# A change to a kernel

A Trainium2 kernel in raw Bass. Each change is traced through the code before it is run; then its result is given, and at the end why.

## The inputs

From the reference program:

~~~python
D_MODEL = 1024
BATCH = 1
SEQ = 1024
DEPTH = 1
CHUNK = 64
HEAD_DIM = 64
A_Q_HEADS = 8
A_KV_HEADS = 2
A_GROUP = A_Q_HEADS // A_KV_HEADS
WINDOW = 128
WIN_CHUNKS = WINDOW // CHUNK
KEY_SPAN = WIN_CHUNKS * CHUNK
B_HEADS = 4
B_V_DIM = 2 * HEAD_DIM
Q_BLOCK = 128
D_FF = 4 * D_MODEL
PLE_DIM = 256
NUM_BUCKETS = 32
MAX_DISTANCE = 128
N_BIAS_HEADS = A_Q_HEADS + B_HEADS
A_Q_W = A_Q_HEADS * HEAD_DIM
A_KV_W = A_KV_HEADS * HEAD_DIM
B_QK_W = B_HEADS * 2 * HEAD_DIM
B_V_W = B_HEADS * B_V_DIM
IN_W = A_Q_W + 2 * A_KV_W + 2 * B_QK_W + B_V_W
MIX_W = A_Q_W + B_V_W
EPS = 1e-6
kernel_name = "hybrid_swa_sink_diffattn_block"
_drawn_inputs = setup_inputs
def setup_inputs(seed: int = 0) -> dict:
    key = jax.random.key(seed)
    ks = jax.random.split(key, 20)
    f32 = jnp.float32
    nrm = lambda k, shape, s: jax.random.normal(k, shape, f32) * s
    gain = lambda k, shape: 1.0 + 0.05 * jax.random.normal(k, shape, f32)
    return {
        "x": nrm(ks[0], (BATCH, SEQ, D_MODEL), 1.0),
        "p": nrm(ks[1], (DEPTH, BATCH, SEQ, PLE_DIM), 1.0),
        "attn_norm_g": gain(ks[2], (DEPTH, D_MODEL)),
        "w_in": nrm(ks[3], (DEPTH, D_MODEL, IN_W), D_MODEL ** -0.5),
        "rel_bias": nrm(ks[4], (NUM_BUCKETS, N_BIAS_HEADS), 0.5),
        "sinks": nrm(ks[5], (DEPTH, A_Q_HEADS), 1.0),
        "lam_q1": nrm(ks[6], (DEPTH, HEAD_DIM), 0.1),
        "lam_k1": nrm(ks[7], (DEPTH, HEAD_DIM), 0.1),
        "lam_q2": nrm(ks[8], (DEPTH, HEAD_DIM), 0.1),
        "lam_k2": nrm(ks[9], (DEPTH, HEAD_DIM), 0.1),
        "subln_g": gain(ks[10], (DEPTH, B_V_DIM)),
        "w_out": nrm(ks[11], (DEPTH, MIX_W, D_MODEL), MIX_W ** -0.5),
        "mlp_norm_g": gain(ks[12], (DEPTH, D_MODEL)),
        "w_up": nrm(ks[13], (DEPTH, D_MODEL, D_FF), D_MODEL ** -0.5),
        "w_down": nrm(ks[14], (DEPTH, D_FF, D_MODEL), D_FF ** -0.5),
        "ple_norm_g": gain(ks[15], (DEPTH, D_MODEL)),
        "w_ple_gate": nrm(ks[16], (DEPTH, D_MODEL, D_MODEL), D_MODEL ** -0.5),
        "w_ple_proj": nrm(ks[17], (DEPTH, PLE_DIM, D_MODEL), PLE_DIM ** -0.5),
        "final_norm_g": gain(ks[18], (D_MODEL,)),
    }
def setup_inputs(seed=0):
    import zlib
    import numpy as np
    out = dict(_drawn_inputs(seed))
    spreads = {}
    factors = {'sinks': 8.0, 'lam_q1': 104.816, 'lam_k2': 101.248, 'ple_norm_g': 23.09, 'lam_k1': 2.943}
    for name, (base, spread) in spreads.items():
        noise = np.random.default_rng([zlib.crc32(name.encode()), seed]).standard_normal(out[name].shape)
        drawn = base * np.exp(spread * noise) if base else spread * noise
        out[name] = __import__('jax').numpy.asarray(drawn.astype(out[name].dtype))
    for name, factor in factors.items():
        out[name] = (out[name] * factor).astype(out[name].dtype)
    return out
~~~

## The kernel

This version passes the check below. Parts that the changes do not touch are left out, as marked.

~~~python
from contextlib import ExitStack
import numpy as np
import concourse.bass as bass
from concourse import mybir
ALU = mybir.AluOpType
ACT = mybir.ActivationFunctionType
F32 = mybir.dt.float32
F32R = mybir.dt.float32r
AX_X = mybir.AxisListType.X
P = 128
T = 1024
D = 1024
DT = D // P
TT = T // P
HALF = T // 2
HD = 64
A_HEADS, B_HEADS = 8, 4
CHUNKS = 8
# ... lines 19 to 25 left out
N_SLOT = 2 * TT
# ... lines 27 to 34 left out
DONE0 = MLP0 - 2
ORDER = (0, 7, 1, 6, 2, 5, 3, 4)
B11, T1, T2, B22, T3, T4, B21 = range(7)
UP = (B11, T1, T2, B21, T3, B22, T4)
STREAMED = (B11, T1, B21, B22, T4)
# ... lines 40 to 75 left out
def pairs_of(c):
    y, x = (1, 0), (3, 2)
    for n in range(c + 1):
        a, third, b, d = (3, 0, 1, 2) if n == 0 else (y[0], y[1], x[0], x[1])
        x, y = (a, d), (third, b)
    return a, b, third, d
# ... lines 82 to 95 left out
def build(nc, x, p, attn_norm_g, w_in, rel_bias, sinks, lam_q1, lam_k1, lam_q2, lam_k2, subln_g, w_out,
          mlp_norm_g, w_up, w_down, ple_norm_g, w_gate, w_ple, final_norm_g, onehot, out):
    ctx = ExitStack()
    with ctx:
# ... lines 100 to 104 left out
        def at(name, shape, dtype, offset):
            return nc.alloc_sbuf_tensor_at(name, shape, dtype, offset=offset)
        def sem(name):
            return ctx.enter_context(nc.semaphore(name))
        KB_ = 1024
        a_u = area(64 * KB_)
        a_h = area(36 * KB_)
        a_z = area(68 * KB_)
        a_ring = area(24 * KB_)
        a_rstd = area(4 * KB_)
        a_acc = area(4 * KB_)
        a_sq = area(4 * KB_)
# ... lines 117 to 123 stand in the diff
        h = at("h", [P, DT * T], F32, a_h)
        k_b = [at(f"k_b{s}", [P, T], F32, a_h + 8 * s * KB_) for s in range(2)]
# ... lines 126 to 142 left out
        at_a = [at("at_a0", [P, T], F32, a_z + 52 * KB_), at("at_a1", [P, T], F32, a_z + 40 * KB_)]
        bias_a = at("bias_a", [P, A_HEADS * 256], F32, a_z + 60 * KB_)
        z_hi = at("z_hi", [P, DT * T], F32R, a_z)
# ... lines 146 to 153 stand in the diff
        p_raw = at("p_raw", [P, TT * PLE], F32, a_z + 52 * KB_)
        pw_raw = at("pw_raw", [P, 4 * P], F32, a_z + 60 * KB_)
        temp = [at("temp0", [P, T], F32, a_z + 64 * KB_), at("temp1", [P, T], F32, a_h + 32 * KB_)]
        y_out = at("y_out", [P, TT * D], F32, a_z)
        w_raw = at("w_raw", [P, 2 * D], F32, a_ring)
        raw_x = [at("raw_x0", [P, D], F32, a_acc), at("raw_x1", [P, D], F32, a_sq)]
# ... lines 160 to 170 left out
        def small(name, n, parts=P):
            return at(name, [parts, n], F32, area((4 * n + 31) // 32 * 32))
# ... lines 173 to 183 left out
        ssq, mean = small("ssq", 8), small("mean", 8)
        ssq_b = small("ssq_b", 16)
        rs8 = small("rs8", 8)
# ... lines 187 to 197 stand in the diff
            return bank((4, 6, 0, 2, 4, 6, 4, 6)[t], 2)
        def keys_b(k):
# ... lines 200 to 218 left out
        blk_done = sem("blk_done")
# ... lines 220 to 235 left out
        mean_ok, pow_ok = sem("mean_ok"), sem("pow_ok")
# ... lines 237 to 250 left out
        a_s, a_r, a_k, a_n, a_m = sem("a_s"), sem("a_r"), sem("a_k"), sem("a_n"), sem("a_m")
        a_e, a_d, a_rd, a_nr = sem("a_e"), sem("a_d"), sem("a_rd"), sem("a_nr")
        a_t, a_at, a_o = sem("a_t"), sem("a_at"), sem("a_o")
        a_hi, a_lo = sem("a_hi"), sem("a_lo")
        h_back, h_back2 = sem("h_back"), sem("h_back2")
# ... lines 256 to 262 stand in the diff
        raw_x_full = [sem("raw_x_full0"), sem("raw_x_full1")]
        up_copied, up_third, up_sum = sem("up_copied"), sem("up_third"), sem("up_sum")
        b11_hi, b21_hi, b12_ok, b22_hi = sem("b11_hi"), sem("b21_hi"), sem("b12_ok"), sem("b22_hi")
        sums_raw, sums_hi, sums_ready = sem("sums_raw"), sem("sums_hi"), sem("sums_ready")
        b11_lo, t_lo, b21_lo, b22_lo = sem("b11_lo"), sem("t_lo"), sem("b21_lo"), sem("b22_lo")
        lo_saved = [sem(f"lo_saved{n}") for n in range(len(STREAMED))]
# ... lines 269 to 286 left out
        def wait_taken(engine, name, half):
            engine.wait_ge(job_free[JOB_BANK[name, half]], JOB_TURN[name, half] + 1)
# ... lines 289 to 305 left out
        def up_product(c, n):
            return stage_block(2 * c, n)
# ... lines 308 to 311 left out
        def a22_slot(g):
            return (g // 2 + g) % 2
# ... lines 314 to 317 left out
        def up_hi_at(x):
            return (B11, B21, B22, T4, T1, T2, T3).index(x) * 2 * T
        def up_lo_at(c, x):
            if x in STREAMED:
                return stream(c, STREAMED.index(x)) % 2 * 2 * T
            return {T2: 2, T3: 3}[x] * 2 * T
        def down_bank(c, n, i):
            a, b, third, d = pairs_of(c)
            pair = ((a, d), (third, b))[n % 2][i // 2]
# ... lines 327 to 332 stand in the diff
        win_v, wout_v, wgate_v = kview(w_in), kview(w_out), kview(w_gate)
        wup_v, wdown_v, wple_v = kview(w_up), kview(w_down), kview(w_ple)
        wout_a = w_out.rearrange("(k p) n -> p k n", p=HD)
        @block.sync
        def _(sp):
            def raw(s):
# ... lines 339 to 377 left out
            for c in range(4):
                h0 = 4 * (c % 2) + 2 * (c // 2)
# ... lines 380 to 422 left out
            def load_part(dst, full, g, kk, cols):
                c = g // 2
                if g % 2 == 0:
                    src = wup_v[:, 4 * kk:4 * kk + 4, c * HALF + cols * 256:c * HALF + (cols + 1) * 256]
                    sp.dma_start(dst.rearrange("p (k m) -> p k m", m=256), src).then_inc(full, 32)
                else:
                    src = wdown_v[:, 4 * c + 2 * kk:4 * c + 2 * kk + 2, cols * HALF:(cols + 1) * HALF]
                    sp.dma_start(dst.rearrange("p (k m) -> p k m", m=HALF), src).then_inc(full, 32)
            def load_a11(g):
                load_part(w_raw[:, 0:D], raw_full[0], g, 0, 0)
            def load_a21(g):
                load_part(w_raw[:, D:2 * D], raw_full[1], g, 0, 1)
# ... lines 435 to 441 stand in the diff
                m = stream(c, i)
                sp.dma_start(up_lo[:, m % 2 * 2 * T:(m % 2 + 1) * 2 * T].bitcast(F32), lo_save[i]).then_inc(lo_in[m % 2], 16)
            for j in range(DT):
# ... lines 445 to 450 stand in the diff
                    sp.wait_ge(b11_lo, 4)
                    save_lo(0, up_lo[:, 0:2 * T])
            sp.wait_ge(lo_done, OUT1 + 7)
# ... lines 454 to 464 stand in the diff
                g = 2 * c
                if c:
                    sp.wait_ge(blk_done, up_product(c, 0) + 1 - DONE0)
                    load_lo(c, 2)
                sp.wait_ge(s_pool, 2 * g + 2)
                sp.wait_ge(s_dve, 2 * g + 2)
# ... lines 471 to 473 left out
                if c:
                    sp.wait_ge(blk_done, up_product(c, 1) + 1 - DONE0)
                    load_lo(c, 3)
                else:
# ... lines 478 to 483 stand in the diff
                sp.wait_ge(blk_done, up_product(c, 3) + 1 - DONE0)
                if c == 0:
                    sp.wait_ge(lo_saved[2], 16)
                    sp.wait_ge(lo_saved[4], 16)
                load_lo(c, 4)
                sp.wait_ge(lo_done, up_product(c, 6) + 1)
                load_a12(g + 1)
                sp.wait_ge(blk_done, up_product(c, 5) + 1 - DONE0)
                if c == 0:
                    for n in (0, 1, 3):
                        sp.wait_ge(lo_saved[n], 16)
# ... lines 495 to 535 left out
            for t in range(TT - 1):
# ... lines 537 to 540 left out
                sp.dma_start(out[0, t * P:(t + 1) * P, :], y_out[:, t * D:(t + 1) * D]).then_inc(y_out_sp, 16)
            sp.wait_ge(y_out_sp, 16 * (TT - 1))
        @block.gpsimd
        def _(pool):
            def split_lo(b, s):
                pool.wait_ge(hi_done, b + 1)
                nc.gpsimd.tensor_tensor(w_lo[:, s * D:(s + 1) * D], w_raw[:, s * D:(s + 1) * D],
                                        w_hi[:, s * D:(s + 1) * D].bitcast(F32), ALU.subtract).then_inc(lo_done, 1)
            nc.gpsimd.memset(ident[:, :], 0.0).then_inc(gpool, 1)
            pool.wait_ge(gpool, 1)
            nc.gpsimd.affine_select(out=ident[:, :], in_=ident[:, :], compare_op=ALU.not_equal, fill=1.0, base=0,
# ... lines 552 to 558 stand in the diff
                                        u_tokens(u_hi, t).bitcast(F32), ALU.subtract).then_inc(x_lo, 1)
            def root(n):
                pool.wait_ge(mean_ok, n)
                nc.gpsimd.tensor_tensor(rs8[:, :], mean[:, :], mhalf[:, :], ALU.pow).then_inc(pow_ok, 1)
# ... lines 563 to 620 left out
            slot = [w_raw[:, 0:D], w_raw[:, D:2 * D]]
            def raw_lo(b, raw):
                s = b % 2
                pool.wait_ge(hi_done, b + 1)
                nc.gpsimd.tensor_tensor(w_lo[:, s * D:(s + 1) * D], raw, w_hi[:, s * D:(s + 1) * D].bitcast(F32),
                                        ALU.subtract).then_inc(lo_done, 1)
            def sum_s2(g):
                pool.wait_ge(s_dve, 2 * g + 1)
                pool.wait_ge(lo_done, stage_block(g, 0) + 1)
                nc.gpsimd.tensor_tensor(slot[0], s_sum[:, :], slot[0], ALU.subtract).then_inc(s_pool, 1)
            def sum_s4(g):
# ... lines 632 to 638 stand in the diff
                    split_lo(OUT1 + j + 2, j % 2)
                elif j == DT - 2:
                    raw_lo(MLP0, slot[0])
# ... lines 642 to 645 left out
            def square(b, j, n, clears):
                pool.wait_ge(ps_free, DT + j + 1)
                pool.wait_ge(sq_ok, DT + n + clears)
                hj = h[:, bass.ds(j * T, T)]
                nc.gpsimd.tensor_tensor(sqt[:, :], hj, hj, ALU.mult).then_inc(sq_t, 1)
                pool.wait_ge(sq_t, DT + n + 1)
                nc.gpsimd.tensor_tensor(acc[:, :], acc[:, :], sqt[:, :], ALU.add).then_inc(sq_ok, 1)
# ... lines 653 to 662 stand in the diff
                    raw_lo(up_product(c, 1), s_sum[:, :])
                raw_lo(up_product(c, 2), slot[0])
                if c:
                    sum_s4(g)
                    raw_lo(up_product(c, 3), a12[:, :])
# ... lines 668 to 674 stand in the diff
                raw_lo(up_product(c, 6), a22[:, :])
                if c == CHUNKS - 1:
                    break
                g += 1
                a22, a12 = raw_x[a22_slot(g)], raw_x[1 - a22_slot(g)]
# ... lines 680 to 722 left out
        def _(act):
# ... lines 724 to 727 left out
            slot = [w_raw[:, 0:D], w_raw[:, D:2 * D]]
# ... lines 729 to 878 left out
            for v in range(N_SLOT):
                step_a(v)
            def gained_piece(x, i, j, half):
# ... lines 882 to 895 stand in the diff
            def first_hi(b, raw):
                s = b % 2
                act.wait_ge(job_done, block_end(b - 2))
                nc.scalar.copy(w_hi[:, s * D:(s + 1) * D], raw).then_inc(hi_done, 1)
            square_half(DT - 1)
            act.wait_ge(a_o, N_SLOT)
            act.wait_ge(sp_lo, 2 * B_HEADS)
            for i in range(4):
                gained_piece(B11, i, i, 0).then_inc(b11_hi, 1)
            early_hi(OUT1 + 2)
            for i in range(4):
                gained_piece(B21, i, i + 4, 0).then_inc(b21_hi, 1)
            for n, j in enumerate(OUT_ORDER):
                if n and n < DT - 2:
                    early_hi(OUT1 + n + 2)
                elif n == DT - 2:
                    act.wait_ge(raw_full[0], raw_count(0))
                    first_hi(MLP0, slot[0])
# ... lines 914 to 940 stand in the diff
                if c:
                    act.wait_ge(dn_free, 32 * (c - 1) + 30)
                    nc.scalar.copy(bank(2 * b, 2), bank(2 * a, 2)).then_inc(up_copied, 1)
                else:
                    nc.scalar.copy(bank(2 * a, 2), bank(2 * b, 2)).then_inc(up_copied, 1)
            def copy_third(c):
                _, _, third, _ = pairs_of(c)
                act.wait_ge(blk_done, up_product(c, 1) + 1 - DONE0)
                nc.scalar.copy(block_raw[RAW[T4]][:, :], bank(2 * third, 2)).then_inc(up_third, 1)
            for c in range(CHUNKS):
                g = 2 * c
                a22, a12 = a22_slot(g), 1 - a22_slot(g)
                last = c == CHUNKS - 1
                if c:
# ... lines 955 to 991 stand in the diff
                                     scale=g_col[:, 16 + e:17 + e]).then_inc(act_hi, 1)
            def square_tile(e):
                act.wait_ge(sq_ok, 2 * DT + 2 + e)
                nc.scalar.activation(sqt[:, :], h[:, e * T:(e + 1) * T], ACT.Square).then_inc(sq_t, 1)
# ... lines 996 to 1054 left out
        def _(pe):
# ... lines 1056 to 1325 left out
            def sums(n, bank_, squares, missing=0):
                pe.wait_ge(sq_ok, (DT + 1) * n + DT - missing)
# ... lines 1328 to 1332 left out
            def step(o, w0, s, xh, xl, first, last, onto=False):
                wh, wl = w_hi[:, s * D + w0:s * D + w0 + P], w_lo[:, s * D + w0:s * D + w0 + P]
                for m, (w, xx) in enumerate(((wh, xh), (wh, xl), (wl, xh))):
                    mm = nc.tensor.matmul(o, w, xx, start=(first and m == 0), stop=(last and m == 2),
                                          skip_group_check=onto)
# ... lines 1338 to 1343 stand in the diff
                    return
                i = STREAMED.index(x)
                m = stream(c, i)
# ... lines 1347 to 1353 stand in the diff
                o = (b if c == 0 else a, third, b, a, b, d, b)[n]
                s = up_product(c, n) % 2
                pe.wait_ge(lo_done, up_product(c, n) + 1)
# ... lines 1357 to 1370 left out
                if 1 in tiles:
                    mm.then_inc(blk_done, 1)
            def products(c, n):
                b = product(c, n)
                x = (B11, T1, T2, B22, T3, T4, B21)[n]
                xh, xl = block_hi[n % 3], block_lo[RAW[x] if n else B11_LO]
                pe.wait_ge(lo_done, b + 1)
# ... lines 1378 to 1384 stand in the diff
                        pe.wait_ge(dn_free, 32 * c + 16 + 2 * i + 2)
                    for kk in range(2):
                        mm = step(down_bank(c, n, i), kk * HALF + i * P, b % 2, xh[:, half_of(kk)], xl[:, half_of(kk)],
                                  n in (0, 1, 5, 6) and kk == 0, kk == 1, n in (2, 3, 4))
                    mm.then_inc(p_done if i < 3 else blk_done, 1)
            def last_tile(e, row, halves, kks=range(2)):
                b = product(CHUNKS - 1, e // 2)
                hi = ((block_hi[0], block_hi[2]), (block_lo[RAW[T1]], block_hi[1]))[row]
                lo = ((block_lo[B11_LO], block_lo[B12_RAW]), (block_lo[RAW[B21]], block_lo[RAW[B22]]))[row]
                for half in halves:
                    for kk in kks:
                        k = 2 * row + kk
                        mm = step(bank(2 * (e % 4) + half), k * 2 * P + e % 2 * P, b % 2, hi[half][:, half_of(kk)],
                                  lo[half][:, half_of(kk)], k == 0, k == 3)
                return mm
# ... lines 1400 to 1405 stand in the diff
                        spread(2, 4)
                        up_products(c, n, range(1, 2))
                    else:
                        up_products(c, n)
                if c < CHUNKS - 1:
                    for n in range(7):
                        products(c, n)
# ... lines 1413 to 1419 stand in the diff
            for e in range(2):
                last_tile(e, 1, range(1)).then_inc(blk_done if e else p_done, 1)
            for e in range(2, DT):
# ... lines 1423 to 1429 stand in the diff
                last_tile(e, 1, range(2)).then_inc(blk_done if e % 2 else p_done, 1)
# ... lines 1431 to 1501 left out
        def _(dve):
# ... lines 1503 to 1623 left out
            def lo_a(v):
                j0 = 2 * (v % 2)
                hi, lo = u_tokens(u_hi, v // 2, j0, j0 + 2), u_tokens(u_lo, v // 2, j0, j0 + 2)
# ... lines 1627 to 1741 left out
            def gained_lo(j, g0, n):
                dve.wait_ge(act_hi, n + 1)
                nc.vector.scalar_tensor_tensor(out=z_lo[:, bass.ds(j * T, T)], in0=h[:, bass.ds(j * T, T)],
                                               scalar=g_col[:, bass.ds(g0 + j, 1)],
                                               in1=z_hi[:, bass.ds(j * T, T)].bitcast(F32), op0=ALU.mult,
                                               op1=ALU.subtract).then_inc(act_ok, 1)
# ... lines 1748 to 1752 left out
            def gained_rest(x, i, j, half, out_at, hi_ok, n, out_ok):
                o = up_hi_at(x) + i * HALF
                dve.wait_ge(hi_ok, n)
                nc.vector.scalar_tensor_tensor(out=up_lo[:, out_at:out_at + HALF],
# ... lines 1757 to 1789 stand in the diff
                dve.wait_ge(raw_full[1], raw_count(g))
                dve.wait_ge(raw_x_full[x], 32 * (g + 1))
                if g:
                    dve.wait_ge(lo_done, stage_block(g - 1, 5 if g % 2 else 3) + 1)
                nc.vector.tensor_tensor(s_sum[:, :], w_raw[:, D:2 * D], raw_x[x][:, :], ALU.add).then_inc(s_dve, 1)
            def sum_s3(g):
                dve.wait_ge(s_pool, 2 * g + 1)
                dve.wait_ge(s_dve, 2 * g + 1)
                nc.vector.tensor_tensor(w_raw[:, D:2 * D], raw_x[a22_slot(g)][:, :], w_raw[:, 0:D],
                                        ALU.subtract).then_inc(s_dve, 1)
            take_out(DT - 1, 0)
            for i in range(4):
# ... lines 1802 to 1814 stand in the diff
                                               scalar=g_col[:, bass.ds(g0 + j, 1)],
                                               in1=z_hi[:, bass.ds(j * T, T)].bitcast(F32), op0=ALU.mult,
                                               op1=ALU.subtract).then_inc(act_ok, 1)
            def first_blocks():
                dve.wait_ge(blk_done, up_product(0, 0) + 1 - DONE0)
                dve.wait_ge(lo_saved[0], 16)
                for i in range(4):
                    gained_rest(B21, i, i + 4, 0, i * HALF, b21_hi, i + 1, b21_lo)
                dve.wait_ge(blk_done, up_product(0, 1) + 1 - DONE0)
                dve.wait_ge(lo_saved[1], 16)
                for i in range(4):
                    gained_rest(B22, i, i + 4, 1, 2 * T + i * HALF, b22_hi, i + 1, b22_lo)
            def plus_third(c, to, n):
                a, b, third, d = pairs_of(c)
                dve.wait_ge(blk_done, up_product(c, n) + 1 - DONE0)
                dve.wait_ge(up_third, c + 1)
                if c:
                    dve.wait_ge(dn_free, 32 * c)
# ... lines 1833 to 1857 stand in the diff
                    if i < 3:
                        dve.wait_ge(p_done, 21 * c + 3 * n + i + 1)
                    else:
                        dve.wait_ge(blk_done, product(c, n) + 1 - DONE0)
# ... lines 1862 to 1866 left out
                    low, high = h[:, i * T:(i + 1) * T], h[:, (i + 4) * T:(i + 5) * T]
                    if n in (0, 6):
                        to = [low[:, half_of(0)]]
                    elif n in (2, 3):
                        to = [low[:, half_of(1)]]
                    elif n == 1:
                        to = [high[:, half_of(1)]]
                    elif n == 5:
                        to = [high[:, half_of(0)]]
                    else:
# ... lines 1877 to 1883 stand in the diff
                last = c == CHUNKS - 1
# ... lines 1885 to 1889 left out
                dve.wait_ge(blk_done, up_product(c, 3) + 1 - DONE0)
# ... lines 1891 to 1895 left out
                plus_third(c, third, 4)
                dve.wait_ge(up_sum, 2 * c + 2)
# ... lines 1898 to 1932 stand in the diff
                gather(c, 4)
                sum_s1(g + 2)
# ... lines 1935 to 2017 left out
~~~

## The check

Each version is built for the chip and then run in the instruction-level simulator with its race detector on. The run must end, and the outputs must be finite and agree with the reference within bounds. A version can fail by a data race, a semaphore race, a deadlock, NaN or inf, wrong values, a read of memory that it has not written, or a refusal by the build. The simulator fills memory that was never written with NaN and refuses most reads of bytes that still belong to an earlier tile.

## Change 1, to the kernel above

~~~diff
--- before.py
+++ after.py
@@ -117,7 +117,6 @@
         u_hi = [at(f"u_hi{r}", [P, DT * HALF], F32R, a_u + 32 * r * KB_) for r in range(2)]
         u_lo = [at(f"u_lo{r}", [P, DT * HALF], F32R, a_u + (32 * r + 16) * KB_) for r in range(2)]
         up_lo = at("up_lo", [P, 4 * 2 * T], F32R, a_u)
-        t_raw = [[at(f"t_raw{x}_{i}", [P, HALF], F32, a_u + (8 * x + 2 * i) * KB_) for i in range(4)] for x in (1, 2, 3)]
         z_lo = at("z_lo", [P, DT * T], F32R, a_u)
         block_lo = [at(f"block_lo{n}", [P, T], F32R, a_u + (32 + 4 * n) * KB_) for n in range(8)]
         block_raw = [at(f"block_raw{n}", [P, T], F32, a_u + (32 + 4 * n) * KB_) for n in range(8)]
@@ -146,8 +145,7 @@
         up_hi = at("up_hi", [P, 7 * 2 * T], F32R, a_z)
         block_hi = [at(f"block_hi{n}", [P, T], F32R, a_z + (56 + 4 * n) * KB_) for n in range(3)]
         t4_lo = at("t4_lo", [P, 2 * T], F32R, a_z + 56 * KB_)
-        t4_raw = [at(f"t4_raw{i}", [P, HALF], F32, a_z + (56 + 2 * i) * KB_) for i in range(4)]
-        b12_raw = [at(f"b12_raw{n}", [P, HALF], F32, a_z + (64 + 2 * n) * KB_) for n in range(2)]
+        first_a12 = at("first_a12", [P, D], F32, a_z + 64 * KB_)
         s_sum = at("s_sum", [P, D], F32, a_h + 32 * KB_)
         ple_hi = at("ple_hi", [P, 2 * T + 4 * P], F32R, a_z + 32 * KB_)
         ple_lo = at("ple_lo", [P, 2 * T + 4 * P], F32R, a_z + 42 * KB_)
@@ -187,11 +185,12 @@
         mean_b = small("mean_b", 8)
         rs_b = small("rs_b", 8)
         mhalf, gb = small("mhalf", 8), small("gb", 1)
-        mone = small("mone", 8)
         assert base[0] <= nc.sbuf_usable_end, base[0] - nc.sbuf_usable_end
         ps = ctx.enter_context(nc.psum_tensor("ps", [P, 8 * 512], F32))
         def bank(b, n=1):
             return ps[:, 512 * b:512 * (b + n)]
+        def b12_bank(i):
+            return bank((2, 3, 2, 5)[i])
         def y_banks(t):
             return bank((0, 4, 2)[t % 3], 2)
         def x_banks(t):
@@ -256,7 +255,6 @@
         act_hi, act_ok = sem("act_hi"), sem("act_ok")
         sq_t, sq_ok = sem("sq_t"), sem("sq_ok")
         z_pos, z_sq = sem("z_pos"), sem("z_sq")
-        mone_ok = sem("mone_ok")
         t_ok, s_dve, s_pool = sem("t_ok"), sem("s_dve"), sem("s_pool")
         op_hi, op_lo = sem("op_hi"), sem("op_lo")
         p_done, dn_free = sem("p_done"), sem("dn_free")
@@ -327,6 +325,9 @@
             return bank(2 * pair + i % 2)
         RAW = {B11: 0, T3: 1, B22: 2, B21: 3, T1: 4, T2: 5, T4: 6}
         B12_RAW, B11_LO = 1, 7
+        T_BANK = {T1: 0, T2: 1, T3: 4, T4: 5}
+        T_ORDER = (T1, T3, T2, T4)
+        r11, r12, r22, r21 = (block_raw[n] for n in (RAW[B11], B12_RAW, RAW[B22], RAW[B21]))
         LAST = 7 * (CHUNKS - 1)
         def kview(w):
             return w.rearrange("(k p) n -> p k n", p=P)
@@ -435,7 +436,8 @@
             def load_a22(g):
                 load_part(raw_x[a22_slot(g)][:, :], raw_x_full[a22_slot(g)], g, 1, 1)
             def load_a12(g):
-                load_part(raw_x[1 - a22_slot(g)][:, :], raw_x_full[1 - a22_slot(g)], g, 1, 0)
+                to = raw_x[1 - a22_slot(g)] if g else first_a12
+                load_part(to[:, :], raw_x_full[1 - a22_slot(g)], g, 1, 0)
             def save_lo(i, src):
                 sp.dma_start(lo_save[i], src.bitcast(F32)).then_inc(lo_saved[i], 16)
             def load_lo(c, i):
@@ -445,6 +447,8 @@
                 load_out(j, 0)
             sp.wait_ge(b_m, 2 * N_UNIT)
             load_a22(0)
+            sp.wait_ge(a_m, N_SLOT)
+            load_a12(0)
             for i, j in enumerate(OUT_ORDER):
                 load_out(j, 1, OUT1 + i)
                 if i == 4:
@@ -454,11 +458,10 @@
             load_a11(0)
             sp.wait_ge(lo_done, OUT1 + 8)
             load_a21(0)
+            sp.wait_ge(t_lo, 13)
+            save_lo(1, up_lo[:, 2 * T:4 * T])
             sp.wait_ge(t_lo, 16)
-            save_lo(1, up_lo[:, 2 * T:4 * T])
             save_lo(4, t4_lo[:, :])
-            sp.wait_ge(sq_ok, 2 * DT + 1)
-            load_a12(0)
             sp.wait_ge(b21_lo, 4)
             save_lo(2, up_lo[:, 0:2 * T])
             for c in range(CHUNKS):
@@ -478,6 +481,8 @@
                     sp.wait_ge(b22_lo, 4)
                     save_lo(3, up_lo[:, 2 * T:4 * T])
                 sp.wait_ge(lo_done, up_product(c, 3) + 1)
+                if c == 0:
+                    sp.wait_ge(sq_ok, 2 * DT + 1)
                 load_a22(g + 1)
                 sp.wait_ge(lo_done, up_product(c, 4) + 1)
                 load_a21(g + 1)
@@ -552,7 +557,6 @@
                                     pattern=[[-1, P]], channel_multiplier=1).then_inc(const_ok, 1)
             nc.gpsimd.memset(ones[:, :], 1.0).then_inc(const_ok, 1)
             nc.gpsimd.memset(mhalf[:, :], -0.5).then_inc(const_ok, 1)
-            nc.gpsimd.memset(mone[:, :], -1.0).then_inc(mone_ok, 1)
             for t in range(0, TT, 2):
                 pool.wait_ge(x_hi, t + 1)
                 nc.gpsimd.tensor_tensor(u_tokens(u_lo, t), temp[0][:, :].rearrange("p (j t) -> p j t", t=P),
@@ -632,7 +636,8 @@
                 x = 1 - a22_slot(g)
                 pool.wait_ge(raw_x_full[x], 32 * (g + 1))
                 pool.wait_ge(lo_done, stage_block(g, 2) + 1)
-                nc.gpsimd.tensor_tensor(s_sum[:, :], raw_x[x][:, :], slot[0], ALU.subtract).then_inc(s_pool, 1)
+                a12 = raw_x[x] if g else first_a12
+                nc.gpsimd.tensor_tensor(s_sum[:, :], a12[:, :], slot[0], ALU.subtract).then_inc(s_pool, 1)
             add_square(DT - 1)
             for j in range(DT):
                 if j < DT - 2:
@@ -653,10 +658,9 @@
             def clear_acc(stats):
                 pool.wait_ge(stat, stats)
                 nc.gpsimd.memset(acc[:, :], 0.0).then_inc(sq_ok, 1)
-            pool.wait_ge(mone_ok, 1)
             for c in range(CHUNKS):
                 g = 2 * c
-                a22, a12 = raw_x[a22_slot(g)], raw_x[1 - a22_slot(g)]
+                a22, a12 = raw_x[a22_slot(g)], raw_x[1 - a22_slot(g)] if c else first_a12
                 if c:
                     raw_lo(up_product(c, 0), slot[0])
                     sum_s2(g)
@@ -668,7 +672,7 @@
                 else:
                     raw_lo(up_product(c, 3), a12[:, :])
                     pool.wait_ge(mean_ok, 2)
-                    nc.gpsimd.tensor_tensor(rs8[:, :], mean[:, :], mone[:, :], ALU.pow).then_inc(pow_ok, 1)
+                    nc.gpsimd.tensor_tensor(rs8[:, :], mean[:, :], mhalf[:, :], ALU.pow).then_inc(pow_ok, 1)
                     sum_s4(g)
                 raw_lo(up_product(c, 4), slot[1])
                 raw_lo(up_product(c, 5), s_sum[:, :])
@@ -882,14 +886,11 @@
                 o = up_hi_at(x) + i * HALF
                 return nc.scalar.activation(up_hi[:, o:o + HALF], h[:, j * T + half * HALF:j * T + (half + 1) * HALF],
                                             ACT.Copy, scale=g_col[:, 8 + j:9 + j])
-            def t_pieces(i):
-                act.wait_ge(sums_raw, 4 * i + 3)
-                for x, raw in zip((T1, T2, T3), t_raw):
-                    o = up_hi_at(x) + i * HALF
-                    nc.scalar.copy(up_hi[:, o:o + HALF], raw[i][:, :]).then_inc(sums_hi, 1)
-                o = up_hi_at(T4) + i * HALF
-                act.wait_ge(sums_raw, 4 * i + 4)
-                nc.scalar.copy(up_hi[:, o:o + HALF], t4_raw[i][:, :]).then_inc(sums_hi, 1)
+            def t_piece(i, n):
+                x = T_ORDER[n]
+                o = up_hi_at(x) + i * HALF
+                act.wait_ge(sums_raw, 4 * i + (n + 1 if x != T2 else 4))
+                nc.scalar.copy(up_hi[:, o:o + HALF], bank(T_BANK[x])).then_inc(sums_hi, 1)
             def slot_hi(b, s, n):
                 act.wait_ge(raw_full[s], raw_count(n))
                 raw_hi(b, slot[s])
@@ -914,27 +915,41 @@
                 elif n == DT - 1:
                     act.wait_ge(s_dve, 1)
                     first_hi(MLP0 + 1, s_sum[:, :])
+                if n % 2 == 0 and n:
+                    for m in range(1, 4):
+                        t_piece(n // 2 - 1, m)
                 wait_taken(act, f"O{j}", 1)
                 if n % 2 == 0:
                     if j >= 2:
-                        act.wait_ge(sums_raw, 4 * (j - 2) + 3)
-                    nc.scalar.activation(b12_raw[j % 2][:, :], h[:, j * T + HALF:(j + 1) * T], ACT.Copy,
+                        act.wait_ge(sums_raw, 4 * (j - 2) + 4)
+                        act.wait_ge(t_lo, 4 * (j - 1))
+                    nc.scalar.activation(b12_bank(j), h[:, j * T + HALF:(j + 1) * T], ACT.Copy,
                                          scale=g_col[:, 8 + j:9 + j]).then_inc(b12_ok, 1)
                 else:
                     gained_piece(B22, j - 4, j, 1).then_inc(b22_hi, 1)
                 square_half(DT + n)
-                if n % 2:
-                    t_pieces(j - 4)
+                if n % 2 == 0:
+                    t_piece(j, 0)
+            for m in range(1, 4):
+                t_piece(3, m)
             def sum_hi(b, raw, ready, n):
                 act.wait_ge(ready, n)
                 raw_hi(b, raw)
             def round_block(dst, raw, ready, n):
                 act.wait_ge(ready, n)
-                nc.scalar.copy(dst[:, :], raw[:, :]).then_inc(op_hi, 1)
+                nc.scalar.copy(dst[:, :], raw).then_inc(op_hi, 1)
+            def square_hidden(c, m, raw, to):
+                act.wait_ge(z_pos, 4 * c + m + 1)
+                nc.scalar.activation(to, raw[:, :], ACT.Square).then_inc(z_sq, 1)
             def round_down(c, n, ready, count):
                 if n >= 3:
                     act.wait_ge(blk_done, product(c, n - 3) + 1 - DONE0)
-                round_block(block_hi[n % 3], block_raw[RAW[(B11, T1, T2, B22, T3, T4, B21)[n]]], ready, count)
+                _, _, third, d = pairs_of(c)
+                if n in (1, 2):
+                    raw = bank(2 * (d if n == 1 else third), 2)
+                else:
+                    raw = block_raw[RAW[(B11, T1, T2, B22, T3, T4, B21)[n]]][:, :]
+                round_block(block_hi[n % 3], raw, ready, count)
             def copy_first(c):
                 a, b, _, _ = pairs_of(c)
                 act.wait_ge(blk_done, up_product(c, 0) + 1 - DONE0)
@@ -955,37 +970,44 @@
                     sum_hi(up_product(c, 1), s_sum[:, :], s_dve, 2 * g + 1)
                 copy_first(c)
                 sum_hi(up_product(c, 2), slot[0], s_pool, 2 * g + 1)
-                sum_hi(up_product(c, 3), raw_x[a12][:, :], raw_x_full[a12], 32 * (g + 1))
+                sum_hi(up_product(c, 3), (raw_x[a12] if c else first_a12)[:, :], raw_x_full[a12], 32 * (g + 1))
                 copy_third(c)
+                sum_hi(up_product(c, 4), slot[1], s_dve, 2 * g + 2)
                 if c == 0:
                     take_rstd(2, 4)
-                sum_hi(up_product(c, 4), slot[1], s_dve, 2 * g + 2)
                 sum_hi(up_product(c, 5), s_sum[:, :], s_pool, 2 * g + 2)
+                square_hidden(c, 0, r11, r11[:, :])
                 round_down(c, 0, z_sq, 4 * c + 1)
                 sum_hi(up_product(c, 6), raw_x[a22][:, :], raw_x_full[a22], 32 * (g + 1))
+                square_hidden(c, 1, r22, r22[:, :])
                 if last:
                     break
                 g += 1
                 a22, a12 = a22_slot(g), 1 - a22_slot(g)
                 slot_hi(product(c, 0), 0, g)
-                round_down(c, 1, t_ok, 4 * c + 1)
+                _, _, _, d = pairs_of(c)
+                square_hidden(c, 2, r12, bank(2 * d, 2))
+                round_down(c, 1, t_ok, 4 * c + 3)
                 sum_hi(product(c, 1), s_sum[:, :], s_dve, 2 * g + 1)
-                round_down(c, 2, t_ok, 4 * c + 2)
+                round_down(c, 2, t_ok, 4 * c + 3)
+                square_hidden(c, 3, r21, r21[:, :])
                 sum_hi(product(c, 2), slot[0], s_pool, 2 * g + 1)
                 round_down(c, 3, z_sq, 4 * c + 2)
                 sum_hi(product(c, 3), s_sum[:, :], s_pool, 2 * g + 2)
-                round_down(c, 4, t_ok, 4 * c + 4)
+                round_down(c, 4, t_ok, 4 * c + 1)
                 sum_hi(product(c, 4), slot[1], s_dve, 2 * g + 2)
-                round_down(c, 5, t_ok, 4 * c + 3)
+                round_down(c, 5, t_ok, 4 * c + 4)
                 sum_hi(product(c, 5), raw_x[a22][:, :], raw_x_full[a22], 32 * (g + 1))
                 round_down(c, 6, z_sq, 4 * c + 4)
                 sum_hi(product(c, 6), raw_x[a12][:, :], raw_x_full[a12], 32 * (g + 1))
                 slot_hi(up_product(c + 1, 0), 0, g + 1)
-            round_block(block_hi[1], block_raw[RAW[B22]], z_sq, 4 * CHUNKS - 2)
+            round_block(block_hi[1], r22[:, :], z_sq, 4 * CHUNKS - 2)
             slot_hi(product(CHUNKS - 1, 0), 0, LAST_STAGE)
-            round_block(block_hi[2], block_raw[B12_RAW], z_sq, 4 * CHUNKS - 1)
+            square_hidden(CHUNKS - 1, 2, r12, r12[:, :])
+            round_block(block_hi[2], r12[:, :], z_sq, 4 * CHUNKS - 1)
             slot_hi(product(CHUNKS - 1, 1), 1, LAST_STAGE)
-            round_block(block_lo[RAW[T1]], block_raw[RAW[B21]], z_sq, 4 * CHUNKS)
+            square_hidden(CHUNKS - 1, 3, r21, r21[:, :])
+            round_block(block_lo[RAW[T1]], r21[:, :], z_sq, 4 * CHUNKS)
             def gained_hi(e):
                 act.wait_ge(ps_free, e + 1)
                 nc.scalar.activation(z_hi[:, e * T:(e + 1) * T], h[:, e * T:(e + 1) * T], ACT.Copy,
@@ -1338,6 +1360,8 @@
                 return mm
             def lo_ready(c, n):
                 x = UP[n]
+                if c == 0 and n == 0:
+                    pe.wait_ge(sums_raw, 10)
                 if x not in STREAMED:
                     if c == 0:
                         pe.wait_ge(t_lo, 16)
@@ -1347,7 +1371,7 @@
                 if m >= 4:
                     pe.wait_ge(lo_in[m % 2], stream_count(m))
                 else:
-                    pe.wait_ge((b11_lo, t_lo, b21_lo, b22_lo)[i], (4, 16, 4, 4)[i])
+                    pe.wait_ge((b11_lo, t_lo, b21_lo, b22_lo)[i], (4, 15, 4, 4)[i])
             def up_products(c, n, tiles=range(2)):
                 a, b, third, d = pairs_of(c)
                 x = UP[n]
@@ -1378,7 +1402,12 @@
                 pe.wait_ge(op_lo, 7 * c + n + 1)
                 for i in range(4):
                     if n < 2 and i in (0, 2):
-                        pe.wait_ge(z_sq, 4 * c + (1, 3, 2, 4)[2 * n + i // 2])
+                        if (n, i) == (0, 2):
+                            pe.wait_ge(op_lo, 7 * c + 2)
+                        elif (n, i) == (1, 0):
+                            pe.wait_ge(t_ok, 4 * c + 4)
+                        else:
+                            pe.wait_ge(z_pos, 4 * c + (1, 4)[n])
                     elif n in (2, 3, 4, 5):
                         pe.wait_ge(dn_free, 32 * c + 4 * (n - 2) + i + 1)
                     elif n == 6:
@@ -1400,6 +1429,7 @@
             for c in range(CHUNKS):
                 for n in range(7):
                     if (c, n) == (0, 2):
+                        pe.wait_ge(t_lo, 16)
                         sums(1, 5, acc_mlp)
                     if (c, n) == (0, 3):
                         up_products(c, n, range(1))
@@ -1413,7 +1443,7 @@
             pe.wait_ge(lo_done, product(CHUNKS - 1, 0) + 1)
             pe.wait_ge(op_lo, LAST + 3)
             for e in range(2):
-                pe.wait_ge(z_sq, 4 * (CHUNKS - 1) + 1 + e)
+                pe.wait_ge(z_pos, 4 * (CHUNKS - 1) + 1 + e)
                 last_tile(e, 0, range(2))
                 last_tile(e, 1, range(1, 2))
             pe.wait_ge(op_lo, LAST + 4)
@@ -1423,7 +1453,7 @@
                 if e % 2 == 0:
                     pe.wait_ge(lo_done, product(CHUNKS - 1, e // 2) + 1)
                 if e < 4:
-                    pe.wait_ge(z_sq, 4 * (CHUNKS - 1) + 1 + e)
+                    pe.wait_ge(z_pos, 4 * (CHUNKS - 1) + 1 + e)
                 else:
                     pe.wait_ge(ps_free, e - 3)
                 last_tile(e, 0, range(2))
@@ -1757,33 +1787,34 @@
                                                in0=h[:, j * T + half * HALF:j * T + (half + 1) * HALF],
                                                scalar=g_col[:, 8 + j:9 + j], in1=up_hi[:, o:o + HALF].bitcast(F32),
                                                op0=ALU.mult, op1=ALU.subtract).then_inc(out_ok, 1)
-            def token_sums(i):
-                t1, t2, t3 = (raw[i][:, :] for raw in t_raw)
+            def token_sum(i, n):
+                x = T_ORDER[n]
+                out = bank(T_BANK[x])
                 g0, g4 = g_col[:, 8 + i:9 + i], g_col[:, 12 + i:13 + i]
                 h0 = h[:, i * T:i * T + HALF]
                 h40, h41 = h[:, (i + 4) * T:(i + 4) * T + HALF], h[:, (i + 4) * T + HALF:(i + 5) * T]
-                dve.wait_ge(b12_ok, i + 1)
-                b12 = b12_raw[i % 2][:, :]
-                nc.vector.scalar_tensor_tensor(out=t1, in0=h0, scalar=g0, in1=b12, op0=ALU.mult,
-                                               op1=ALU.subtract).then_inc(sums_raw, 1)
-                nc.vector.scalar_tensor_tensor(out=t3, in0=h41, scalar=g4, in1=b12, op0=ALU.mult,
-                                               op1=ALU.subtract).then_inc(sums_raw, 1)
-                dve.wait_ge(sums_raw, 4 * i + 1)
-                nc.vector.scalar_tensor_tensor(out=t2, in0=h41, scalar=g4, in1=t1, op0=ALU.mult,
-                                               op1=ALU.add).then_inc(sums_raw, 1)
-                dve.wait_ge(sums_raw, 4 * i + 3)
-                nc.vector.scalar_tensor_tensor(out=t4_raw[i][:, :], in0=h40, scalar=g4, in1=t2,
-                                               op0=ALU.mult, op1=ALU.subtract).then_inc(sums_raw, 1)
-            def sums_rest(i):
-                dve.wait_ge(sums_raw, 4 * i + 4)
-                for n, (x, raw) in enumerate(zip((T1, T2, T3), t_raw)):
-                    o, to = up_hi_at(x) + i * HALF, (n + 1) * 2 * T + i * HALF
-                    dve.wait_ge(sums_hi, 4 * i + n + 1)
-                    nc.vector.tensor_tensor(up_lo[:, to:to + HALF], raw[i][:, :], up_hi[:, o:o + HALF].bitcast(F32),
-                                            ALU.subtract).then_inc(t_lo, 1)
-                o = up_hi_at(T4) + i * HALF
-                dve.wait_ge(sums_hi, 4 * i + 4)
-                nc.vector.tensor_tensor(t4_lo[:, i * HALF:(i + 1) * HALF], t4_raw[i][:, :],
+                if x == T1:
+                    in0, g, in1, op = h0, g0, b12_bank(i), ALU.subtract
+                    dve.wait_ge(b12_ok, i + 1)
+                    if i:
+                        dve.wait_ge(sums_raw, 4 * i)
+                        dve.wait_ge(t_lo, 4 * i)
+                elif x == T3:
+                    in0, g, in1, op = h41, g4, b12_bank(i), ALU.subtract
+                elif x == T2:
+                    in0, g, in1, op = h41, g4, bank(T_BANK[T1]), ALU.add
+                else:
+                    in0, g, in1, op = h40, g4, bank(T_BANK[T2]), ALU.subtract
+                    dve.wait_ge(sums_raw, 4 * i + 3)
+                nc.vector.scalar_tensor_tensor(out=out, in0=in0, scalar=g, in1=in1, op0=ALU.mult,
+                                               op1=op).then_inc(sums_raw, 1)
+            def sum_rest(i, n):
+                x = T_ORDER[n]
+                o = up_hi_at(x) + i * HALF
+                to = (up_lo_at(0, x) if x != T4 else 0) + i * HALF
+                dve.wait_ge(sums_raw, 4 * i + n + 1)
+                dve.wait_ge(sums_hi, 4 * i + n + 1)
+                nc.vector.tensor_tensor((t4_lo if x == T4 else up_lo)[:, to:to + HALF], bank(T_BANK[x]),
                                         up_hi[:, o:o + HALF].bitcast(F32), ALU.subtract).then_inc(t_lo, 1)
             def sum_s1(g):
                 x = a22_slot(g)
@@ -1802,13 +1833,18 @@
                 gained_rest(B11, i, i, 0, i * HALF, b11_hi, i + 1, b11_lo)
             dve.wait_ge(h_back2, 32)
             for n, j in enumerate(OUT_ORDER):
-                if n == DT - 1:
-                    sum_s1(0)
                 take_out(j, 1)
-                if n % 2:
-                    wait_taken(dve, f"O{j}", 1)
-                    token_sums(j - 4)
-                    sums_rest(j - 4)
+                wait_taken(dve, f"O{j}", 1)
+                if n % 2 == 0:
+                    token_sum(j, 0)
+                    sum_rest(j, 0)
+                    if n == DT - 2:
+                        sum_s1(0)
+                else:
+                    for m in range(1, 4):
+                        token_sum(j - 4, m)
+                    for m in range(1, 4):
+                        sum_rest(j - 4, m)
             def gained_lo(j, g0, n):
                 dve.wait_ge(act_hi, n + 1)
                 nc.vector.scalar_tensor_tensor(out=z_lo[:, bass.ds(j * T, T)], in0=h[:, bass.ds(j * T, T)],
@@ -1833,25 +1869,21 @@
                 nc.vector.tensor_tensor(bank(2 * to, 2), bank(2 * b, 2), block_raw[RAW[T4]][:, :], ALU.subtract
                                         ).then_inc(up_sum, 1)
             def hidden(c, m, pair, half, raw):
-                n = 4 * c + m
                 z = bank(2 * pair, 2).rearrange("p (i t) -> p i t", t=HALF)
                 to = raw[:, :].rearrange("p (i t) -> p i t", t=HALF)
                 r = rstd[:, half_of(half)].unsqueeze(1).to_broadcast([P, 2, HALF])
                 nc.vector.scalar_tensor_tensor(out=to, in0=z, scalar=0.0, in1=r, op0=ALU.max,
                                                op1=ALU.mult).then_inc(z_pos, 1)
-                dve.wait_ge(z_pos, n + 1)
-                nc.vector.scalar_tensor_tensor(out=to, in0=z, scalar=0.0, in1=to, op0=ALU.max,
-                                               op1=ALU.mult).then_inc(z_sq, 1)
             def rest(count, lo, raw, hi):
                 dve.wait_ge(op_hi, count)
-                nc.vector.tensor_tensor(block_lo[lo][:, :], block_raw[raw][:, :], hi[:, :].bitcast(F32),
-                                        ALU.subtract).then_inc(op_lo, 1)
+                nc.vector.tensor_tensor(block_lo[lo][:, :], raw, hi[:, :].bitcast(F32), ALU.subtract).then_inc(op_lo, 1)
             def rest_of(c, n):
+                _, _, third, d = pairs_of(c)
                 x = RAW[(B11, T1, T2, B22, T3, T4, B21)[n]]
-                rest(7 * c + n + 1, B11_LO if n == 0 else x, x, block_hi[n % 3])
-            def block_sum(to, low, high, op=ALU.subtract):
-                nc.vector.tensor_tensor(block_raw[to][:, :], block_raw[low][:, :], block_raw[high][:, :],
-                                        op).then_inc(t_ok, 1)
+                raw = bank(2 * (d if n == 1 else third), 2) if n in (1, 2) else block_raw[x][:, :]
+                rest(7 * c + n + 1, B11_LO if n == 0 else x, raw, block_hi[n % 3])
+            def block_sum(to, low, high):
+                nc.vector.tensor_tensor(to, low, high, ALU.subtract).then_inc(t_ok, 1)
             def gather(c, n):
                 d0 = 32 * c + 4 * n if n < 5 else 32 * c + 4 * n + 4
                 for i in range(4):
@@ -1877,7 +1909,6 @@
                         to = [high[:, half_of(0)], high[:, half_of(1)]]
                     for hq in to:
                         nc.vector.tensor_tensor(hq, o, hq, ALU.add).then_inc(dn_free, 1)
-            r11, r12, r22, r21 = (block_raw[n] for n in (RAW[B11], B12_RAW, RAW[B22], RAW[B21]))
             for c in range(CHUNKS):
                 a, b, third, d = pairs_of(c)
                 g = 2 * c
@@ -1898,35 +1929,37 @@
                 hidden(c, 1, third, 1, r22)
                 if last:
                     dve.wait_ge(z_sq, 4 * c + 2)
-                    rest(LAST + 2, RAW[B22], RAW[B22], block_hi[1])
+                    rest(LAST + 2, RAW[B22], r22[:, :], block_hi[1])
                 dve.wait_ge(blk_done, up_product(c, 5) + 1 - DONE0)
                 hidden(c, 2, d, 1, r12)
                 dve.wait_ge(z_sq, 4 * c + 3)
                 if last:
-                    rest(LAST + 3, B12_RAW, B12_RAW, block_hi[2])
-                else:
-                    block_sum(RAW[T1], B12_RAW, RAW[B11])
-                    dve.wait_ge(t_ok, 4 * c + 1)
-                    block_sum(RAW[T2], RAW[B22], RAW[T1])
+                    rest(LAST + 3, B12_RAW, r12[:, :], block_hi[2])
+                    dve.wait_ge(blk_done, up_product(c, 6) + 1 - DONE0)
+                    hidden(c, 3, b, 0, r21)
+                    dve.wait_ge(z_sq, 4 * c + 4)
+                    rest(LAST + 4, RAW[B21], r21[:, :], block_lo[RAW[T1]])
+                    break
+                d2, third2 = bank(2 * d, 2), bank(2 * third, 2)
+                block_sum(block_raw[RAW[T3]][:, :], r22[:, :], d2)
+                dve.wait_ge(t_ok, 4 * c + 1)
+                block_sum(d2, d2, r11[:, :])
+                dve.wait_ge(t_ok, 4 * c + 2)
+                block_sum(third2, r22[:, :], d2)
                 dve.wait_ge(blk_done, up_product(c, 6) + 1 - DONE0)
                 hidden(c, 3, b, 0, r21)
-                dve.wait_ge(z_sq, 4 * c + 4)
-                if last:
-                    rest(LAST + 4, RAW[B21], RAW[B21], block_lo[RAW[T1]])
-                    break
-                dve.wait_ge(t_ok, 4 * c + 2)
                 rest_of(c, 1)
-                block_sum(RAW[T4], RAW[B21], RAW[T2])
                 dve.wait_ge(t_ok, 4 * c + 3)
                 rest_of(c, 2)
+                dve.wait_ge(z_sq, 4 * c + 4)
+                block_sum(block_raw[RAW[T4]][:, :], r21[:, :], third2)
                 gather(c, 0)
-                block_sum(RAW[T3], RAW[B22], B12_RAW)
-                dve.wait_ge(t_ok, 4 * c + 4)
                 rest_of(c, 3)
                 sum_s3(g + 1)
                 gather(c, 1)
                 rest_of(c, 4)
                 gather(c, 2)
+                dve.wait_ge(t_ok, 4 * c + 4)
                 rest_of(c, 5)
                 gather(c, 3)
                 rest_of(c, 6)
~~~

### Trace

1. The diff, in order.
- Allocations: `t_raw`, `t4_raw`, `b12_raw` and `mone` go; `first_a12` takes 4 KiB at a_z+64. `b12_bank` maps i to PSUM banks 2, 3, 2, 5; `T_BANK` puts T1, T2, T3, T4 in banks 0, 1, 4, 5.
- SP: `load_a12(0)` moves early behind `a_m`. Save 1 waits for `t_lo` 13. The `sq_ok` wait moves to `load_a22(1)`.
- Pool: a12 of stage 0 comes from `first_a12`; the second root uses `mhalf`.
- ACT: `t_piece` replaces `t_pieces`, b12 goes to PSUM, `square_hidden` does the squaring, and rounds 1 and 2 read PSUM.
- PE: waits on `sums_raw`, `t_lo`, `op_lo`, `t_ok` and `z_pos` change.
- DVE: `token_sum`/`sum_rest` are split, `hidden` loses its second product, and block sums are reordered and use banks of d and third.

2. Arithmetic. Before, relu(z)·(1/mean)·relu(z); now `Square` of relu(z)·mean^-0.5. The two are equal. T3 = B22−B12, T1 = B12−B11, T2 = B22−T1 and T4 = B21−T2 keep their signs. `mhalf` is filled at the head of the pool queue and `root` already uses it, so removing `mone_ok` strands no reader.

3. Operand rules. VectorE may take one tensor input from PSUM. T1 and T3 read `b12_bank`, T2 reads bank 0, T4 reads bank 1; each other input is h in SBUF. `block_sum(d2, d2, r11)`, `block_sum(third2, r22, d2)` and the T4 sum each have one PSUM input. All PSUM writes are fp32. Pool touches only SBUF.

4. First token trip, i=0. ACT writes b12(0) in bank 2, `b12_ok` 1. DVE writes T1 in bank 0, `sums_raw` 1. ACT copies bank 0, `sums_hi` 1; `sum_rest(0,0)` waits for it, `t_lo` 1. At n=1 DVE writes T3 (bank 4, count 2), T2 (bank 1, count 3) and T4 (bank 5, count 4). Could ACT read bank 1 while DVE reads it for T4? The Trainium skill's PSUM page calls even two reads of one bank and quadrant by different engines a collision. For T2 ACT waits for `4 * i + 4`, which closes it. The later rests wait for `sums_hi` 2, 3, 4.

5. Middle trip, i=2. b12(2) reuses bank 2. ACT waits for `sums_raw` 4 and `t_lo` 4, past both reads of b12(0). T1(2) waits for `sums_raw` 8 and `t_lo` 8, so bank 0 is free.

6. Last trip, i=3. b12(3) goes to bank 5, where T4(2) lies. ACT's own copy of T4(2) comes just before. DVE's `sum_rest(2,3)` is `t_lo` 12, while ACT waits only for 4·(3−1)=8. Is this a race? ACT also executes `wait_taken(act, "O3", 1)`. DVE reaches `take_out(3, 1)` at n=6, after the n=5 rests. VectorE is strict FIFO, and with the pipeline flush after each op a later take completes after that rest, provided the take supplies the job_free increment, which its use in DVE's own `wait_taken` indicates; its body is omitted. T4(3) writes bank 5 after `sums_raw` 15, past the reads by T1(3) and T3(3).

7. Entry to the MLP. pairs_of(0) is a=3, b=1, third=0, d=2. Product 0 writes banks 2 and 3: `sums_raw` 10 covers both readers of b12(2), and 6 covers b12(1). Product 1 writes banks 0 and 1: `t_lo` 15 requires `sums_hi` 15, which requires `sums_raw` 16, so T4's read of bank 1 is over. The statistics in bank 5 wait for `t_lo` 16. The banks of the O jobs are in omitted lines.

8. Cycle test at n=2. DVE's rest of T3(0) waits for ACT's copy, which follows `early_hi(OUT1+4)`. If that helper waits like `first_hi`, it needs job OUT1+2, whose bank would be freed by earlier takes if the jobs alternate; the helper and bank map are omitted. At n=6 `first_hi(MLP0)` needs OUT1+6 in the same manner. `sum_s1(0)` at n=6 needs load_a21(0), thus the low part of OUT1+7, whose high part ACT makes at n=5. No printed cycle appears.

9. `first_a12` fills a_z+64..68, shared with `bias_a`, `temp0` and `block_hi[2]`. The load waits for all `a_m`. Its last read is `sum_s4(0)`, `s_pool` 2; ACT waits for that in `sum_hi(up_product(0, 5))` before it can round block 2. `raw_x[1]` is first loaded by load_a22(1), behind `s_pool` 2 and the moved `sq_ok` 17. Counts on `raw_x_full[1]` remain 32, then 64.

10. `t_lo` 13 is T1(3), so save 1 reads finished data. Save 4 waits for 16. Does the rounding into `block_hi[0]` outrun save 4's read of `t4_lo`? The printed ACT lines hold no `lo_saved[4]` wait. The old load_a12(0) was issued after save 4, yet the DMA page says two DMAs are unordered without a completion wait, so that placement was no guard by itself. The DVE lines around `hidden(0, 0)` are omitted, and nothing printed removes a wait on that save.

11. Hidden blocks, c=0. Squares count `z_sq` 1..4 in ACT order. `square_hidden(2)` writes pair d after `z_pos` 3. DVE waits for `z_sq` 3, writes T3 over r12 (block_raw[1], already read), then T1 in d2 after `t_ok` 1 and T2 in third2 after `t_ok` 2. ACT rounds 1 and 2 only at `t_ok` 3, so it does not read d2 beside the T2 sum. The rests wait for `op_hi`. T4 reads third2 after the third rest in queue order and after `z_sq` 4. Rounds 3 to 6 wait for z_sq 2, t_ok 1, t_ok 4, z_sq 4, which are the right producers.

12. PE reuse. Product 0 tile 0 uses pair a after `z_pos` 1; tile 2 uses d after `op_lo` 2, the rest of T1. Product 1 tile 0 uses third after `t_ok` 4, T4's read; tile 2 uses b after `z_pos` 4. ACT's square 3 precedes anything that needs product 0, and DVE emits T4 before `gather(c, 0)`, so these waits resolve.

13. Last chunk, c=7. ACT squares r12 and r21 in place at z_pos 31 and 32. Rounds wait for z_sq 30, 31, 32, and DVE's rests for LAST+2..4. PE's `z_pos` waits release only z banks; operands are gated by `op_lo`. Bank reuse holds.

14. Weighing. No certain fault appears. The riskiest access is ACT's b12(3) write into bank 5, closed by `wait_taken(act, f"O{j}", 1)` with DVE's queue order rather than by the `t_lo` wait. The remaining doubts are the omitted O-job banks and the guard on save 4; a failure there would be a race. The forecast is a pass.

Verdict before the run: it passes the check (chance of passing: 70 in 100).

### Result

The version failed with a data race.

~~~text
RaceCondition: Single-core race (core 0)
WRITE(block_hi0_108) without proper synchronization with prior op READ(t4_lo_111) that updates lo_saved4 to 16, but this WRITE only waited on lo_saved4 >= 0. The prior op is SDMA packets on HWDGE queue of SP (qSPDynamicHW) engines 0,1,2,3,4,5,6,7,8,9,10,11,12,13,14,15 (#143 on engine 0).
Prior Instruction I-360 :  SP DMACopy wait:S[t_lo]>=16 out=[dt.float32@lo_save4_set:[[2048, 128], [1, 2048]]] in=[dt.float32@t4_lo_111_set:[[2048, 128], [1, 2048]]] queue=qSPDynamicHW mode=Copy oob_is_err=True cce_op=AluOpType.bypass single_packet=False ant_dge_precooked=True  update:S[lo_saved4]+=16
Current Instruction I-2055 : ACT TensorCopy wait:S[z_sq]>=1 out=[dt.float32r@block_hi0_108_set:[[1024, 128], [1, 1024]]] in=[dt.float32@block_raw0_63_set:[[1024, 128], [1, 1024]]]  update:S[op_hi]++1
~~~

## Trying a fix

The message sets save 4's DMA read of `t4_lo`, a_z+56 to 64 KiB, against ACT's first write of `block_hi[0]`, a_z+56 to 60, which waits only for `z_sq` 1. Step 10 asked about this pair and wrongly dismissed the old guard. Before, `load_a12(0)` followed save 4 on the same SP queue. On each shared ring its writes came after save 4's reads, and ACT waited for its 32 in `sum_hi(up_product(c, 3), ...)` before rounding. The change issues that load before save 4, so its completion proves nothing about the read. The repair gives ACT `lo_saved[4]` at 16 before `round_down(0, 0)`. That also covers `block_hi[1]`, a_z+60 to 64, rounded later on the same queue. Moving the load back would undo its early start. Saves 0 to 3 have printed waits before reuse.

~~~diff
--- before.py
+++ after.py
@@ -978,4 +978,6 @@
                 sum_hi(up_product(c, 5), s_sum[:, :], s_pool, 2 * g + 2)
                 square_hidden(c, 0, r11, r11[:, :])
+                if c == 0:
+                    act.wait_ge(lo_saved[4], 16)
                 round_down(c, 0, z_sq, 4 * c + 1)
                 sum_hi(up_product(c, 6), raw_x[a22][:, :], raw_x_full[a22], 32 * (g + 1))
~~~

All 16 increments of save 4 now precede both rounds over `t4_lo`. The wait cannot close a cycle: SP issues save 4 after `t_lo` 16, before it enters the chunk loop, and nothing that it needs comes from the rounds. No count or byte moves, and SP's own wait on the same semaphore stands. The remaining risk is a second fault behind this one, in the PSUM block sums or the changed waits of the later chunks, where the recount finds none. Chance of passing: 86 in 100.

The patched version passed the check.

The run confirms that the ACT wait removes the reported race and that nothing behind it fails the check; the patched version was not run on a chip. The patch cures the fault and keeps the early `load_a12(0)`. It gives up only the overlap of save 4's read with ACT's first rounding and the ACT work queued behind it. For save 3 the wait is printed, but the load that next reuses its bytes is likely in left-out lines.

## Why change 1 failed

The deciding rule is on the Trainium skill's DMA page: when a later descriptor of one engine's queue completes, an earlier one has finished reading. By its engine-count rule both 128-partition transfers use all 16 engines, so the old load's full count covered the save's read. The missing order is real on a chip too: a late save could store rounded B11 values as T4's low part. How often is not run.

The trace in hindsight. Step 10 asked the right question and closed it wrongly. It said the old placement of `load_a12(0)` "was no guard by itself" because two DMAs are unordered. That rule concerns bytes that an earlier DMA writes. Here the earlier DMA reads, and the later one's completion on every engine covers that read.

Step 10 also leaned on "nothing printed removes a wait on that save", which holds only for waits that name `lo_saved[4]`. The diff deletes `load_a12(0)` after `save_lo(4, t4_lo[:, :])` and puts it before the `OUT_ORDER` loads. Following its consumer, ACT's wait for `raw_x_full[a12]` at 32, would have shown the lost cover. SP's own `lo_saved[4]` wait precedes `load_lo(c, 4)`, and no printed ACT wait before the rounding depends on that load.

Step 14 therefore ranked the bank 5 write as riskiest and left save 4 as a doubt under a pass. In the patched version, which passed, that bank 5 write is unchanged.

To carry over. When a DMA is removed, or moved ahead of an earlier-issued DMA on the same queue, check whether a wait on its full count was also what protected the earlier DMA's source from being overwritten. On an SP or ACT queue such a wait covers the earlier reads only on the engines that both transfers use.
